# A change to a kernel

A Trainium2 kernel in raw Bass. Each change is traced through the code before it is run; then its result is given, and at the end why.

## The inputs

From the reference program:

~~~python
D_MODEL = 2048
BATCH = 1
SEQ = 512
DEPTH = 1
HEAD_DIM = 64
N_MIX_HEADS = D_MODEL // HEAD_DIM
MIX_WIDTH = N_MIX_HEADS * HEAD_DIM
A_HEADS = N_MIX_HEADS // 4
A_KV_HEADS = 2
A_WINDOW = 128
A_BLOCK = 128
B_HEADS = N_MIX_HEADS // 4
MOBA_BLOCK = 256
MOBA_TOPK = 3
MOBA_Q_CHUNK = 32
C_HEADS = N_MIX_HEADS - A_HEADS - B_HEADS
C_PATTERNS = ((128, 1), (512, 4), (2048, 16))
MEM_LEN = 256
X_HEADS = 4
X_HEAD_DIM = 128
X_WIDTH = X_HEADS * X_HEAD_DIM
D_FF = -(-8 * D_MODEL // (3 * 256)) * 256
EPS = 1e-5
SPLIT_WIDTHS = (A_HEADS * HEAD_DIM, A_KV_HEADS * HEAD_DIM, A_KV_HEADS * HEAD_DIM,
                B_HEADS * HEAD_DIM, B_HEADS * HEAD_DIM, B_HEADS * HEAD_DIM,
                C_HEADS * HEAD_DIM, C_HEADS * HEAD_DIM, C_HEADS * HEAD_DIM)
IN_WIDTH = sum(SPLIT_WIDTHS)
kernel_name = 'hybrid_swa_moba_dilated_trunk'
_drawn_inputs = setup_inputs
def setup_inputs(seed: int = 0) -> dict:
    key = jax.random.key(seed)
    ks = jax.random.split(key, 20)
    f32 = jnp.float32
    def w(k, fan_in, fan_out):
        return jax.random.normal(k, (DEPTH, fan_in, fan_out), f32) * fan_in ** -0.5
    def gain(k, n):
        return 1.0 + 0.02 * jax.random.normal(k, (DEPTH, n), f32)
    return {
        'x': jax.random.normal(ks[0], (BATCH, SEQ, D_MODEL), f32),
        'mem': jax.random.normal(ks[1], (BATCH, MEM_LEN, D_MODEL), f32),
        'norm_mix': gain(ks[2], D_MODEL),
        'w_in': w(ks[3], D_MODEL, IN_WIDTH),
        'sinks': 0.5 * jax.random.normal(ks[4], (DEPTH, A_HEADS), f32),
        'gain_a': gain(ks[5], A_HEADS * HEAD_DIM),
        'gain_b': gain(ks[6], B_HEADS * HEAD_DIM),
        'gain_c': gain(ks[7], C_HEADS * HEAD_DIM),
        'w_out': w(ks[8], MIX_WIDTH, D_MODEL),
        'norm_xattn': gain(ks[9], D_MODEL),
        'norm_mem': gain(ks[10], D_MODEL),
        'wq_x': w(ks[11], D_MODEL, X_WIDTH),
        'wk_x': w(ks[12], D_MODEL, X_WIDTH),
        'wv_x': w(ks[13], D_MODEL, X_WIDTH),
        'wo_x': w(ks[14], X_WIDTH, D_MODEL),
        'norm_ffn': gain(ks[15], D_MODEL),
        'w_gate': w(ks[16], D_MODEL, D_FF),
        'w_up': w(ks[17], D_MODEL, D_FF),
        'w_down': w(ks[18], D_FF, D_MODEL),
        'norm_final': 1.0 + 0.02 * jax.random.normal(ks[19], (D_MODEL,), f32),
    }
def setup_inputs(seed=0):
    import zlib
    import numpy as np
    out = dict(_drawn_inputs(seed))
    spreads = {}
    factors = {'sinks': 4.393,
     'gain_a': 7.423,
     'gain_b': 7.189,
     'gain_c': 5.29,
     'norm_xattn': 8.0,
     'norm_mem': 8.0,
     'norm_ffn': 4.946,
     'norm_final': 2.917}
    for name, (base, spread) in spreads.items():
        noise = np.random.default_rng([zlib.crc32(name.encode()), seed]).standard_normal(out[name].shape)
        drawn = base * np.exp(spread * noise) if base else spread * noise
        out[name] = __import__('jax').numpy.asarray(drawn.astype(out[name].dtype))
    for name, factor in factors.items():
        out[name] = (out[name] * factor).astype(out[name].dtype)
    return out
~~~

## The kernel

This version passes the check below. Parts that the changes do not touch are left out, as marked.

~~~python
from contextlib import ExitStack
import concourse.bass as bass
from concourse import mybir
F32 = mybir.dt.float32
F32R = mybir.dt.float32r
ACT = mybir.ActivationFunctionType
ALU = mybir.AluOpType
AX_X = mybir.AxisListType.X
P = 128
SEQ = 512
D_MODEL = 2048
KT = D_MODEL // P
TB = SEQ // P
HEAD_DIM = 64
# ... lines 15 to 19 left out
UT = 8
NJ = 4
CH = 4
# ... lines 23 to 25 left out
LOWEST = -3.0e38
B_PAIRS, C_PAIRS, A_PAIRS = 4, 8, 4
BC_PAIRS = B_PAIRS + C_PAIRS
PAIRS = BC_PAIRS + A_PAIRS
MIX_SCALE = HEAD_DIM ** -0.5
# ... lines 31 to 33 left out
Q_KA = Q_BC + BC_PAIRS
Q_VA = Q_KA + 1
Q_QA = Q_VA + 1
Q_OUT = Q_QA + 1
# ... lines 38 to 42 left out
G_MIX, G_OUT, G_X, G_MEM, G_FFN, G_FIN = (KT * n for n in range(6))
N_GAINS = 6 * KT
S_X, S_B, S_C, S_A, S_H1, S_MEM, S_H2, S_FIN = range(1, 9)
R_X, R_XCOL, R_B, R_C, R_A, R_H1, R_MEM, R_MEMCOL, R_H2, R_FIN = range(1, 11)
SLOT_X, SLOT_B, SLOT_C, SLOT_A, SLOT_H1, SLOT_MEM, SLOT_H2, SLOT_FIN = 0, 1, 0, 1, 0, 1, 0, 1
# ... lines 48 to 50 left out
        self.rows, self.cols, self.banks = rows, cols, banks
# ... lines 52 to 56 left out
    cols={0: (0, 0, 2), 1: (256, 1, 2), 2: (512, 2, 2), 3: (768, 3, 1)}, banks=2)
CAUSAL = Layout(
    rows=[(3, 0, 512, 0, 0), (2, 0, 384, 512, 128), (0, 0, 128, 896, 384), (1, 0, 256, 1024, 256)],
    cols={0: (0, 0, 4), 1: (512, 1, 3), 3: (896, 3, 1), 2: (1024, 2, 2)}, banks=3)
E_COLS = 1280
def build(nc, xT, memT, stream, gains, sinks, bias_table, identity, outT):
    with ExitStack() as ctx:
        def sb(stack, name, shape, dt=F32):
            return stack.enter_context(nc.sbuf_tensor(name, shape, dt))
        def sem(name):
            return ctx.enter_context(nc.semaphore(name))
        w_raw = sb(ctx, "w_raw", [P, NJ, UT * P])
        w_hi = sb(ctx, "w_hi", [P, NJ, UT * P], F32R)
        w_lo = sb(ctx, "w_lo", [P, NJ, UT * P], F32R)
        act_hi = sb(ctx, "act_hi", [P, KT, SEQ], F32R)
        act_lo = sb(ctx, "act_lo", [P, KT, SEQ], F32R)
        rstd = sb(ctx, "rstd", [P, SEQ])
        root = sb(ctx, "root", [P, SEQ])
        square_sum = sb(ctx, "square_sum", [P, 2, SEQ])
        squares = sb(ctx, "squares", [P, 2, SEQ])
        proj_raw = sb(ctx, "proj_raw", [P, SEQ])
        ident = sb(ctx, "ident", [P, P], F32R)
# ... lines 79 to 84 left out
        rstd_col = small[:, 5:9]
# ... lines 86 to 93 left out
        with ExitStack() as mixing:
# ... lines 95 to 102 left out
            v_hi = sb(mixing, "v_hi", [P, TB, P], F32R)
            v_lo = sb(mixing, "v_lo", [P, TB, P], F32R)
            bias = sb(mixing, "bias", [P, 2, SEQ])
            vo = sb(mixing, "vo", [P, PAIRS, SEQ])
# ... lines 107 to 131 left out
        ps = ctx.enter_context(nc.psum_tensor("ps", [P, 8, SEQ], F32))
# ... lines 133 to 135 left out
        w_used = [sem(f"w_used{j}") for j in range(NJ)]
# ... lines 137 to 140 left out
        x_again_landed = sem("x_again_landed")
        mem_landed = sem("mem_landed")
        bias_landed = [sem(f"bias_landed{n}") for n in range(2)]
# ... lines 144 to 151 stand in the diff
        out_squared = sem("out_squared")
        out_square_added = sem("out_square_added")
        norm_summed = sem("norm_summed")
        norm_root = sem("norm_root")
        norm_ready = sem("norm_ready")
        v_copied = sem("v_copied")
        v_hi_done = sem("v_hi_done")
        v_lo_done = sem("v_lo_done")
        proj_raw_done = sem("proj_raw_done")
# ... lines 161 to 166 stand in the diff
        scored = [[sem(f"scored{n}_{b}") for b in range(3)] for n in range(2)]
        max_taken = sem("max_taken")
# ... lines 169 to 175 left out
        turned = [[sem(f"turned{n}_{b}") for b in range(3)] for n in range(2)]
# ... lines 177 to 179 left out
        out_copied = [sem(f"out_copied{n}") for n in range(2)]
# ... lines 181 to 211 left out
        def passed(eng, semaphore, count):
            if not isinstance(count, int) or count > 0:
                eng.wait_ge(semaphore, count)
# ... lines 215 to 219 left out
        def k_event(pair):
            return 2 * min(pair, BC_PAIRS) + 1 if isinstance(pair, int) else 2 * pair + 1
        def q_event(pair):
            return BC_PAIRS + pair + 2 if isinstance(pair, int) and pair > BC_PAIRS else 2 * pair + 2
        def fill_quad(pair):
            return pair + (Q_BC + 1)
        def at(pair, n):
            return isinstance(pair, int) and pair == n
# ... lines 228 to 232 left out
        def head_bank(n, b):
            return 2 + 3 * n + b
# ... lines 235 to 249 left out
        def _(pool):
# ... lines 251 to 253 left out
            def load_bias(pair):
                for n in range(2):
                    if not isinstance(pair, int) or pair > 0:
                        pool.wait_ge(neg_ready[n], pair)
                    pool.dma_start(bias[:, n, :], bias_table[bass.ds(pair * 2 + n, 1)].rearrange("a p n -> (a p) n"))\
                        .then_inc(bias_landed[n], 16)
# ... lines 260 to 263 left out
            def add_squares(base, slot, width):
                for k in range(KT):
# ... lines 266 to 268 left out
                    nc.gpsimd.tensor_tensor(square_sum[:, slot, :width], square_sum[:, slot, :width],
                                            squares[:, k % 2, :width], ALU.add).then_inc(square_added, 1)
# ... lines 271 to 274 left out
            def add_out_squares(slot, pair):
                for n in range(2):
                    pool.wait_ge(out_copied[n], pair + 1)
                passed(pool, out_square_added, pair)
                nc.gpsimd.tensor_tensor(squares[:, 0, :], one(vo, pair), one(vo, pair), ALU.mult).then_inc(out_squared, 1)
                pool.wait_ge(out_squared, pair + 1)
                nc.gpsimd.tensor_tensor(square_sum[:, slot, :], square_sum[:, slot, :], squares[:, 0, :],
                                        ALU.add).then_inc(out_square_added, 1)
            load_bias(1)
            add_out_squares(SLOT_B, 0)
            with pool.Fori(1, B_PAIRS) as pair:
                load_bias(pair + 1)
                add_out_squares(SLOT_B, pair)
            clear_sum(SLOT_C, S_X, 2)
# ... lines 289 to 297 stand in the diff
            pool.wait_ge(act_lo_done, 2 * KT)
            pool.dma_start(mem_raw[:, :, :], memT.rearrange("(k p) n -> p k n", p=P)).then_inc(mem_landed, 16)
            clear_sum(SLOT_H1, S_C, 4)
# ... lines 301 to 307 left out
            pool.wait_ge(norm_ready, R_FIN)
            for n in range(KT):
                if out_engine[n] == 1:
                    pool.wait_ge(gained, n + 1)
                    nc.gpsimd.tensor_tensor(h[:, n, :], h[:, n, :], rstd[:, :], ALU.mult).then_inc(out_ready[1], 1)
        @block.scalar
        def _(act):
# ... lines 315 to 320 left out
            act.dma_start(proj_raw[:, 0:P], identity).then_inc(tables_landed, 16)
            def split(q, j):
                act.wait_ge(w_landed[j], q * 16 + 16)
                passed(act, w_used[j], q)
                nc.scalar.activation(w_hi[:, j, :], w_raw[:, j, :], ACT.Copy).then_inc(w_hi_done[j], 1)
            def scaled_hi(k, src, column):
                nc.scalar.activation(one(act_hi, k), src, ACT.Copy, scale=gain_col(column, k)).then_inc(act_hi_done, 1)
            def gain_col(column, k):
                if isinstance(k, int):
                    return gain[:, column + k:column + k + 1]
                return gain[:, bass.ds(k + column, 1)]
# ... lines 332 to 340 stand in the diff
                    act.wait_ge(proj_raw_done, k_event(pair))
                    nc.scalar.activation(k_twice[rows_of(n), n, :], proj_raw[rows_of(n), :], ACT.Copy)\
                        .then_inc(proj_hi_done[n], 1)
                for n in range(2):
                    last = nc.scalar.activation(k_twice[rows_of(1 - n), n, :], proj_raw[rows_of(n), :], ACT.Copy)
                last.then_inc(k_doubled, 1)
            def q_hi(pair):
                for n in range(2):
# ... lines 349 to 356 stand in the diff
                act.wait_ge(x_landed[u], 16)
                for k in (2 * u, 2 * u + 1):
# ... lines 359 to 362 left out
            nc.scalar.activation(ident[:, :], proj_raw[:, 0:P], ACT.Copy).then_inc(ident_set, 1)
            for u in range(2 * NJ, NJ * (Q_BC + 1) + 3):
# ... lines 365 to 368 left out
                if u < NJ * Q_BC + NJ and u % 8 == 3:
                    group = u // 8 - 1
                    act.wait_ge(w_used[3], 2 * group + 2)
                    act.wait_ge(norm_ready, R_XCOL)
                    for b in range(TB):
                        slots = vo[:, NJ * group:NJ * (group + 1), b * P:(b + 1) * P]
                        nc.scalar.activation(slots, ps[:, 4 * (group % 2) + b, :].rearrange("p (s n) -> p s n", n=P),
                                             ACT.Copy, scale=rstd_col[:, b:b + 1]).then_inc(v_copied, 1)
                if u == NJ * Q_BC + 5:
                    k_hi(0)
            q_hi(0)
            def stage_v(pair):
                if at(pair, 0):
                    act.wait_ge(v_copied, 3 * TB)
                else:
                    own_wait(act, pair)
                    act.wait_ge(mixed[1], pair)
# ... lines 386 to 397 stand in the diff
                    nc.scalar.activation(sink_exp[n], sink_arg[n], ACT.Exp)
                for i, _, w, c, _ in layout(pair).rows:
                    last = nc.scalar.activation(probs[n][:, c:c + w], probs[n][:, c:c + w], ACT.Exp,
                                                bias=neg_max[n][:, i:i + 1], accum_out=row_sum[n][:, i:i + 1])
                last.then_inc(exp_done[n], 1)
# ... lines 403 to 409 stand in the diff
                for i, _, w, c, _ in lay.rows:
                    last = nc.scalar.activation(probs_hi[:, c:c + w], probs[n][:, c:c + w], ACT.Copy,
                                                scale=row_inv[n][:, i:i + 1])
                last.then_inc(probs_hi_done[n], 1)
            def turned_hi(n, pair, lay=None):
                lay = lay or layout(pair)
                for b in range(lay.banks):
                    act.wait_ge(turned[n][b], pair + 1)
                    w = lay.widths[b]
                    nc.scalar.activation(probsT_hi[:, b * SEQ:b * SEQ + w], ps[:, head_bank(n, b), :w], ACT.Copy)\
                        .then_inc(pT_hi_done[n][b], 1)
            def copy_out(n, pair):
                own_wait(act, pair)
                act.wait_ge(mixed[n], pair + 1)
                rows = rows_of(n)
                dst = vo[rows, pair, :] if isinstance(pair, int) else \
# ... lines 426 to 493 stand in the diff
            def square_h(count, n):
                act.wait_ge(square_added, count - 1)
                nc.scalar.activation(squares[:, n % 2, :], h[:, n, :], ACT.Square).then_inc(squared, 1)
# ... lines 497 to 504 stand in the diff
                    own_wait(act, g)
                    act.wait_ge(h_added, g * 2 + (m + 1))
# ... lines 507 to 513 stand in the diff
                    act.wait_ge(w_used[k % NJ], Q_MEM + k // NJ)
                nc.scalar.activation(mem_hi[:, k % 4, :], mem_raw[:, k, :], ACT.Copy,
                                     scale=gain_col(G_MEM, k)).then_inc(mem_hi_done, 1)
# ... lines 517 to 519 left out
            out_quad(KT // 2 - 1, (0, 1, 2))
            act.wait_ge(w_used[3], Q_MEM)
# ... lines 522 to 529 left out
            def x_query_hi(n):
                act.wait_ge(xq_raw_done, n + 1)
                nc.scalar.activation(xq_hi[:, :], proj_raw[:, :], ACT.Copy).then_inc(xq_hi_done, 1)
# ... lines 533 to 538 left out
            for b in range(MB):
                nc.scalar.activation(vm_hi[:, b, :], ps[:, 6 + b, :], ACT.Copy,
                                     scale=rstd_col[:, b:b + 1]).then_inc(vm_hi_done, 1)
# ... lines 542 to 615 left out
        def _(dve):
            def split(q, j):
                dve.wait_ge(w_hi_done[j], q + 1)
                nc.vector.tensor_tensor(w_lo[:, j, :], w_raw[:, j, :], w_hi[:, j, :].bitcast(F32), ALU.subtract)\
                    .then_inc(w_lo_done[j], 1)
            def scaled_lo(event, k, src, column):
                dve.wait_ge(act_hi_done, event)
# ... lines 623 to 625 left out
            def invert(event, dst, src):
                dve.wait_ge(norm_root, event)
                nc.vector.reciprocal(dst, src).then_inc(norm_ready, 1)
# ... lines 629 to 634 left out
            def stage_v(pair):
                dve.wait_ge(v_hi_done, pair + 1)
                nc.vector.tensor_tensor(v_lo[:, :, :].rearrange("p b n -> p (b n)"), one(vo, pair),
                                        v_hi[:, :, :].rearrange("p b n -> p (b n)").bitcast(F32), ALU.subtract)\
# ... lines 639 to 657 stand in the diff
                                            k_twice[rows_of(n), n, :].bitcast(F32), ALU.subtract)\
                        .then_inc(proj_lo_done[n], 1)
# ... lines 660 to 666 stand in the diff
                                            q_both[rows_of(n), n, :].bitcast(F32), ALU.subtract)\
                        .then_inc(proj_lo_done[n], 1)
            for u in range(2 * NJ, NJ * (Q_BC + 1) + 3):
                split(u // NJ, u % NJ)
                if u == 9:
                    invert(R_X, rstd[:, :], root[:, :])
                    invert(R_XCOL, rstd_col, root_col)
                    dve.wait_ge(norm_ready, R_X)
# ... lines 675 to 677 left out
            def maxima(n, pair, with_sink):
                lay = layout(pair)
                landed = in_register(dve, pair * 16 + 16)
                count = in_register(dve, pair + 1)
                bank = -1
                col = 2 * (pair - BC_PAIRS) + n if with_sink else 0
                for m, (i, _, w, c, bias_at) in enumerate(lay.rows):
                    if c // SEQ != bank:
                        bank = c // SEQ
# ... lines 687 to 690 left out
                    first = sink[:, col:col + 1] if with_sink else LOWEST
# ... lines 692 to 701 left out
            def invert_sums(n, pair, with_sink):
                dve.wait_ge(exp_done[n], pair + 1)
                if with_sink:
                    nc.vector.tensor_tensor(row_sum[n], row_sum[n], sink_exp[n], ALU.add).then_inc(sink_added, 1)
                    dve.wait_ge(sink_added, 2 * (pair - BC_PAIRS) + n + 1)
                nc.vector.reciprocal(row_inv[n], row_sum[n]).then_inc(inv_done[n], 1)
            def normalized_lo(n, pair):
                dve.wait_ge(probs_hi_done[n], pair + 1)
                for i, _, w, c, _ in layout(pair).rows:
                    last = nc.vector.scalar_tensor_tensor(probs_lo[:, c:c + w], probs[n][:, c:c + w], row_inv[n][:, i:i + 1],
                                                          probs_hi[:, c:c + w].bitcast(F32), ALU.mult, ALU.subtract)
                last.then_inc(probs_lo_done[n], 1)
            def turned_lo(n, pair, lay=None):
                lay = lay or layout(pair)
                for b in range(lay.banks):
                    dve.wait_ge(pT_hi_done[n][b], pair + 1)
                    w = lay.widths[b]
# ... lines 719 to 802 stand in the diff
                nc.vector.scalar_tensor_tensor(mem_lo[:, k % 4, :], mem_raw[:, k, :], gain[:, G_MEM + k:G_MEM + k + 1],
                                               mem_hi[:, k % 4, :].bitcast(F32), ALU.mult, ALU.subtract)\
# ... lines 805 to 807 left out
            out_quad(KT // 2 - 1, (0, 1))
            for k in range(KT):
# ... lines 810 to 813 left out
                if k == 7:
                    invert(R_H1, rstd[:, :], root[:, :])
                    dve.wait_ge(norm_ready, R_H1)
            def x_query_raw(n):
                dve.wait_ge(w_used[2 * (n % 2) + 1], Q_XQ + n // 2 + 1)
# ... lines 819 to 946 left out
        def _(pe):
            def product(out, l_hi, l_lo, r_hi, r_lo, start, stop, **more):
                nc.tensor.matmul(out, l_hi, r_hi, start=start, stop=False, **more)
                nc.tensor.matmul(out, l_hi, r_lo, start=False, stop=False, **more)
                return nc.tensor.matmul(out, l_lo, r_hi, start=False, stop=stop, **more)
            def unit_ready(q, j):
                pe.wait_ge(w_lo_done[j], q + 1)
# ... lines 954 to 965 left out
            def sum_squares(sums, bank, width=SEQ, cols=None):
                last = nc.tensor.matmul(ps[:, bank, :width], ones[:, :], sums, start=True, stop=True)
                if cols:
                    col_bank, first, blocks = cols
                    for b in range(blocks):
                        last = nc.tensor.matmul(ps[:, col_bank, first + b:first + b + 1], sums[:, b * P:(b + 1) * P],
                                                ones[:, 0:1], start=True, stop=True)
                last.then_inc(norm_summed, 1)
            for group in range(3):
# ... lines 975 to 978 left out
                for u in range(2 * NJ):
# ... lines 980 to 985 left out
                    for b in range(TB):
                        for t in range(2):
# ... lines 988 to 990 left out
                            tok = slice(b * P, (b + 1) * P)
                            cols = slice(t * SEQ, (t + 1) * SEQ)
# ... lines 993 to 1000 left out
            def scores(n, pair, lay):
# ... lines 1002 to 1004 left out
                for m, (i, first_key, w, c, _) in enumerate(lay.rows):
# ... lines 1006 to 1008 left out
                    tok = slice(i * P, (i + 1) * P)
# ... lines 1010 to 1015 left out
            def turn(n, pair, lay):
# ... lines 1017 to 1025 left out
                for x, (dst, src) in enumerate(blocks):
# ... lines 1027 to 1030 left out
                    if x == len(blocks) - 1 or blocks[x + 1][0] // SEQ != b:
                        last.then_inc(turned[n][b], 1)
            def mix(n, pair, lay):
                out = ps[:, head_bank(n, 2), :]
                if lay.banks < 3:
                    pe.wait_ge(out_copied[n], pair)
                    if pair == BC_PAIRS:
                        pe.wait_ge(norm_root, (R_B, R_C)[n])
                for b in reversed(range(lay.banks)):
                    pe.wait_ge(pT_lo_done[n][b], pair + 1)
                order = sorted(lay.cols)
                for j in order:
                    c, i0, count = lay.cols[j]
                    w = count * P
                    last = product(out[:, i0 * P:i0 * P + w], v_hi[:, j, :], v_lo[:, j, :],
# ... lines 1046 to 1130 stand in the diff
                    pe.wait_ge(h_added, KT)
                    pe.wait_ge(square_added, 2 * KT)
                    sum_squares(square_sum[:, SLOT_H1, :], 0)
                unit_ready(Q_MEM + k // NJ, j)
                pe.wait_ge(mem_lo_done, k + 1)
                m = k % 4
                for n in range(X_HEADS):
                    cols = slice(n * P, (n + 1) * P)
                    product(ps[:, 2 + n, :MEM_LEN], w_hi[:, j, cols], w_lo[:, j, cols], mem_hi[:, m, :], mem_lo[:, m, :],
                            k == 0, k == KT - 1)
                for b in range(MB):
                    tok = slice(b * P, (b + 1) * P)
                    last = product(ps[:, 6 + b, :], mem_hi[:, m, tok], mem_lo[:, m, tok], w_hi[:, j, X_HEADS * P:],
                                   w_lo[:, j, X_HEADS * P:], k == 0, k == KT - 1)
                last.then_inc(w_used[j], 1)
            def x_query(n, halves=(0, 1)):
                if n == 1:
                    pe.wait_ge(norm_root, R_MEMCOL)
# ... lines 1149 to 1152 left out
            def x_scores(n):
                pe.wait_ge(xq_lo_done, n + 1)
                pe.wait_ge(km_lo_done, X_HEADS)
                for i in range(TB):
                    tok = slice(i * P, (i + 1) * P)
# ... lines 1158 to 1167 left out
            def x_mix(n):
# ... lines 1169 to 1172 left out
                cols = slice(n * P, (n + 1) * P)
# ... lines 1174 to 1194 left out
            def narrow_quads(q, r_hi, r_lo, slot, added):
                for u in range(2 * NJ):
# ... lines 1197 to 1199 left out
                    for m in range(2):
                        for k in range(CH):
                            cols = slice((m * CH + k) * P, (m * CH + k + 1) * P)
# ... lines 1203 to 1254 left out
        return np.concatenate(parts, axis=1)
# ... lines 1256 to 1258 left out
    at, parts = 0, []
# ... lines 1260 to 1262 left out
    qa, ka, va, qb, kb, vb, qc, kc, vc = parts
    heads = [x for p in range(A_PAIRS) for x in (p, p + A_PAIRS)]
    qa = qa.reshape(D_MODEL, 2 * A_PAIRS, HEAD_DIM)[:, heads].reshape(D_MODEL, a_w)
    units = []
# ... lines 1267 to 1324 left out
~~~

## The check

Each version is built for the chip and then run in the instruction-level simulator with its race detector on. The run must end, and the outputs must be finite and agree with the reference within bounds. A version can fail by a data race, a semaphore race, a deadlock, NaN or inf, wrong values, a read of memory that it has not written, or a refusal by the build. The simulator fills memory that was never written with NaN and refuses most reads of bytes that still belong to an earlier tile.

## Change 1, to the kernel above

~~~diff
--- before.py
+++ after.py
@@ -144,8 +144,9 @@
         consts_set = sem("consts_set")
         act_hi_done = sem("act_hi_done")
         act_lo_done = sem("act_lo_done")
-        out_scaled = sem("out_scaled")
+        out_scaled_a = sem("out_scaled_a")
         out_scaled_b = sem("out_scaled_b")
+        out_scaled_c = sem("out_scaled_c")
         squared = sem("squared")
         square_added = sem("square_added")
         square_sum_clear = sem("square_sum_clear")
@@ -161,6 +162,8 @@
         proj_hi_done = [sem(f"proj_hi_done{n}") for n in range(2)]
         proj_lo_done = [sem(f"proj_lo_done{n}") for n in range(2)]
         k_doubled = sem("k_doubled")
+        va_raw_done = sem("va_raw_done")
+        va_turned = sem("va_turned")
         xq_raw_done = sem("xq_raw_done")
         xq_hi_done = sem("xq_hi_done")
         xq_lo_done = sem("xq_lo_done")
@@ -289,9 +292,16 @@
             with pool.Fori(B_PAIRS, BC_PAIRS) as pair:
                 load_bias(pair + 1)
                 add_out_squares(SLOT_C, pair)
+            load_bias(BC_PAIRS + 1)
             clear_sum(SLOT_A, S_B, 3)
+            def scale_outs(done, event, inverse, first, count):
+                pool.wait_ge(norm_ready, event)
+                for t in range(first, first + count):
+                    nc.gpsimd.tensor_tensor(vo[:, t, :], vo[:, t, :], inverse, ALU.mult).then_inc(done, 1)
+            scale_outs(out_scaled_b, R_B, root[:, :], 0, B_PAIRS)
+            scale_outs(out_scaled_c, R_C, squares[:, 1, :], B_PAIRS, C_PAIRS)
             for pair in range(BC_PAIRS, PAIRS):
-                if pair + 1 < PAIRS:
+                if BC_PAIRS < pair < PAIRS - 1:
                     load_bias(pair + 1)
                 add_out_squares(SLOT_A, pair)
             pool.dma_start(h[:, :, :], xT.rearrange("(k p) n -> p k n", p=P)).then_inc(x_again_landed, 16)
@@ -332,9 +342,9 @@
             def square(count, src, width=SEQ):
                 passed(act, square_added, count - 1)
                 nc.scalar.activation(squares[:, count % 2, :width], src, ACT.Square).then_inc(squared, 1)
-            def take_root(summed, event, dst, src, n_features):
+            def take_root(summed, event, dst, src, n_features, inverted=None):
                 act.wait_ge(norm_summed, summed)
-                passed(act, norm_ready, event - 1)
+                passed(act, norm_ready, event - 1 if inverted is None else inverted)
                 nc.scalar.activation(dst, src, ACT.Sqrt, bias=eps, scale=1.0 / n_features).then_inc(norm_root, 1)
             def k_hi(pair):
                 for n in range(2):
@@ -349,8 +359,6 @@
                     act.wait_ge(proj_raw_done, q_event(pair))
                     nc.scalar.activation(q_both[rows_of(n), n, :], proj_raw[rows_of(n), :], ACT.Copy)\
                         .then_inc(proj_hi_done[n], 1)
-            def turn_count(pair, b):
-                return pair + 1
             act.wait_ge(gains_landed, 16)
             for u in range(2 * NJ):
                 split(u // NJ, u % NJ)
@@ -386,12 +394,10 @@
                 nc.scalar.activation(v_hi[:, :, :].rearrange("p b n -> p (b n)"), one(vo, pair), ACT.Copy)\
                     .then_inc(v_hi_done, 1)
             def stage_va():
-                act.wait_ge(w_used[1], Q_VA + 1)
+                act.wait_ge(va_turned, 1)
                 act.wait_ge(mixed[1], BC_PAIRS)
-                for b in range(TB):
-                    last = nc.scalar.activation(v_hi[:, b, :], ps[:, 1, b * P:(b + 1) * P], ACT.Copy,
-                                                scale=rstd_col[:, b:b + 1])
-                last.then_inc(v_hi_done, 1)
+                nc.scalar.activation(v_hi[:, :, :].rearrange("p b n -> p (b n)"), ps[:, 1, :], ACT.Copy)\
+                    .then_inc(v_hi_done, 1)
             def exponentials(n, pair, with_sink):
                 act.wait_ge(neg_ready[n], pair + 1)
                 if with_sink:
@@ -403,7 +409,7 @@
             def normalized_hi(n, pair):
                 lay = layout(pair)
                 if n == 1:
-                    act.wait_ge(turned[0][lay.banks - 1], turn_count(pair, lay.banks - 1))
+                    act.wait_ge(turned[0][lay.banks - 1], pair + 1)
                 else:
                     passed(act, turned[1][1], pair)
                 act.wait_ge(inv_done[n], pair + 1)
@@ -426,68 +432,75 @@
                     vo[rows, bass.ds(pair, 1), :].rearrange("p a n -> p (a n)")
                 nc.scalar.activation(dst, ps[rows, head_bank(n, 2), :], ACT.Copy).then_inc(out_copied[n], 1)
             def out_hi(t):
-                if C_PAIRS <= t < BC_PAIRS:
+                if t < C_PAIRS:
+                    act.wait_ge(out_scaled_c, t + 1)
+                elif t < BC_PAIRS:
                     act.wait_ge(out_scaled_b, t - C_PAIRS + 1)
                 else:
-                    act.wait_ge(out_scaled, t + 1 if t < C_PAIRS else t + 1 - B_PAIRS)
+                    act.wait_ge(out_scaled_a, t - BC_PAIRS + 1)
                 scaled_hi(t, vo[:, OUT_ORDER[t], :], G_OUT)
             def cycle(pair):
                 f = fill_quad(pair)
-                first, a = at(pair, 0), isinstance(pair, int) and pair >= BC_PAIRS
-                before = pair - 1
-                if not first:
-                    turned_hi(1, before)
-                    copy_out(1, before)
-                if not a:
-                    stage_v(pair)
-                exponentials(0, pair, a)
+                if not at(pair, 0):
+                    turned_hi(1, pair - 1)
+                    copy_out(1, pair - 1)
+                stage_v(pair)
+                exponentials(0, pair, False)
                 normalized_hi(0, pair)
-                if not (at(pair, PAIRS - 1) or at(pair, PAIRS - 2)):
-                    split(Q_QA if at(pair, BC_PAIRS + 1) else f, 3)
-                exponentials(1, pair, a)
-                if not a or pair == BC_PAIRS:
-                    split(f + 1, 0)
-                    split(f + 1, 1)
-                    if a:
-                        stage_va()
-                        take_root(S_B, R_B, root[:, :], ps[:, 4, :], B_PAIRS * P)
-                    else:
-                        k_hi(pair + 1)
-                    turned_hi(0, pair)
-                    normalized_hi(1, pair)
-                    split(f + 1, 2)
+                split(f, 3)
+                exponentials(1, pair, False)
+                split(f + 1, 0)
+                split(f + 1, 1)
+                turned_hi(0, pair)
+                normalized_hi(1, pair)
+                k_hi(pair + 1)
+                split(f + 1, 2)
+                copy_out(0, pair)
+                q_hi(pair + 1)
+            def last_cycle(m):
+                pair = BC_PAIRS + m
+                turned_hi(1, pair - 1)
+                for t in {2: range(4), 3: range(C_PAIRS, BC_PAIRS)}.get(m, ()):
+                    if t % 4 == 0:
+                        act.wait_ge(w_used[2 if t < UT else 3], Q_QA + 1)
+                    out_hi(t)
+                copy_out(1, pair - 1)
+                exponentials(0, pair, True)
+                normalized_hi(0, pair)
+                if m < 2:
+                    split(Q_VA + m, 3)
+                if m == 2:
+                    for t in range(4, C_PAIRS):
+                        out_hi(t)
+                exponentials(1, pair, True)
+                if m == 0:
+                    take_root(S_B, R_B, root[:, :], ps[:, 4, :], B_PAIRS * P)
+                    take_root(S_C, R_C, squares[:, 1, :], ps[:, 7, :], C_PAIRS * P, R_B - 1)
+                early, late = ((Q_QA, 0), (Q_OUT, 0), (Q_OUT, 2), (Q_OUT + 1, 0))[m], \
+                    ((Q_QA, 1), (Q_OUT, 1), (Q_OUT, 3), (Q_OUT + 1, 1))[m]
+                split(*early)
+                turned_hi(0, pair)
+                if m == 0:
+                    stage_va()
+                normalized_hi(1, pair)
+                if m == 0:
+                    split(*late)
+                    split(Q_QA, 2)
                     copy_out(0, pair)
-                    if a:
-                        act.wait_ge(out_scaled_b, B_PAIRS)
-                        take_root(S_C, R_C, root[:, :], ps[:, 7, :], C_PAIRS * P)
                     q_hi(pair + 1)
-                elif pair < PAIRS - 1:
-                    j = 2 * (pair - BC_PAIRS - 1)
-                    split(Q_OUT, j)
-                    turned_hi(0, pair)
-                    normalized_hi(1, pair)
-                    split(Q_OUT, j + 1)
-                    q_hi(pair + 1)
+                else:
+                    if m < 3:
+                        q_hi(pair + 1)
                     copy_out(0, pair)
-                else:
-                    for t in range(4):
-                        out_hi(t)
-                    turned_hi(0, pair)
-                    normalized_hi(1, pair)
-                    for t in range(4, 8):
-                        out_hi(t)
-                    split(Q_OUT + 1, 0)
-                    copy_out(0, pair)
-                    split(Q_OUT + 1, 1)
+                    split(*late)
             cycle(0)
             with act.Fori(1, BC_PAIRS) as pair:
                 cycle(pair)
-            for pair in range(BC_PAIRS, PAIRS):
-                cycle(pair)
+            for m in range(A_PAIRS):
+                last_cycle(m)
             turned_hi(1, PAIRS - 1)
             copy_out(1, PAIRS - 1)
-            for t in range(C_PAIRS, BC_PAIRS):
-                out_hi(t)
+            act.wait_ge(out_scaled_b, B_PAIRS)
             take_root(S_A, R_A, root[:, :], ps[:, 5, :], A_PAIRS * P)
             for t in range(BC_PAIRS, PAIRS):
                 out_hi(t)
@@ -497,8 +510,7 @@
             def out_quad(g, units):
                 q = g + (Q_OUT + 1)
                 for j in units:
-                    if j < 3:
-                        split(q, j)
+                    split(q, j)
                 for m in range(2):
                     if m:
                         split(q, 3)
@@ -507,7 +519,10 @@
                     act.wait_ge(square_added, g * 2 + (KT + m - 1))
                     nc.scalar.activation(squares[:, m, :], one(h, g * 2 + m), ACT.Square).then_inc(squared, 1)
             out_quad(0, (2,))
-            with act.Fori(1, KT // 2 - 1) as g:
+            for j in range(2):
+                split(Q_OUT + 2, j)
+            out_quad(1, (2,))
+            with act.Fori(2, KT // 2 - 1) as g:
                 out_quad(g, (0, 1, 2))
             def mem_part(k):
                 if k >= 4:
@@ -639,19 +654,17 @@
                     .then_inc(v_lo_done, 1)
             def stage_va():
                 dve.wait_ge(v_hi_done, BC_PAIRS + 1)
-                for b in range(TB):
-                    last = nc.vector.scalar_tensor_tensor(v_lo[:, b, :], ps[:, 1, b * P:(b + 1) * P], rstd_col[:, b:b + 1],
-                                                          v_hi[:, b, :].bitcast(F32), ALU.mult, ALU.subtract)
-                last.then_inc(v_lo_done, 1)
+                nc.vector.tensor_tensor(v_lo[:, :, :].rearrange("p b n -> p (b n)"), ps[:, 1, :],
+                                        v_hi[:, :, :].rearrange("p b n -> p (b n)").bitcast(F32), ALU.subtract)\
+                    .then_inc(v_lo_done, 1)
             def proj_scaled(event, q, j, bank, scale):
                 dve.wait_ge(w_used[j], q + 1)
                 for n in range(2):
                     passed(dve, proj_lo_done[n], event - 1)
-                nc.vector.scalar_tensor_tensor(proj_raw[:, :], ps[:, bank, :], scale, rstd[:, :], ALU.mult, ALU.mult)\
-                    .then_inc(proj_raw_done, 1)
+                return nc.vector.scalar_tensor_tensor(proj_raw[:, :], ps[:, bank, :], scale, rstd[:, :], ALU.mult, ALU.mult)
             def key(pair, q, bank=1):
                 e = k_event(pair)
-                proj_scaled(e, q, 1, bank, 1.0)
+                proj_scaled(e, q, 1, bank, 1.0).then_inc(proj_raw_done, 1)
                 for n in range(2):
                     dve.wait_ge(proj_hi_done[n], e)
                     nc.vector.tensor_tensor(k_lo[rows_of(n), :], proj_raw[rows_of(n), :],
@@ -660,7 +673,7 @@
             def query(pair, q, j=3, bank=0):
                 e = q_event(pair)
                 dve.wait_ge(k_doubled, min(pair, BC_PAIRS) + 1 if isinstance(pair, int) else pair + 1)
-                proj_scaled(e, q, j, bank, MIX_SCALE)
+                proj_scaled(e, q, j, bank, MIX_SCALE).then_inc(proj_raw_done, 1)
                 for n in range(2):
                     dve.wait_ge(proj_hi_done[n], e)
                     nc.vector.tensor_tensor(q_both[rows_of(1 - n), n, :], proj_raw[rows_of(n), :],
@@ -719,84 +732,86 @@
                     nc.vector.tensor_tensor(probsT_lo[:, b * SEQ:b * SEQ + w], ps[:, head_bank(n, b), :w],
                                             probsT_hi[:, b * SEQ:b * SEQ + w].bitcast(F32), ALU.subtract)\
                         .then_inc(pT_lo_done[n][b], 1)
-            def scale_outs(event, done, first, count):
-                dve.wait_ge(norm_root, event)
-                nc.vector.reciprocal(root[:, :], root[:, :]).then_inc(norm_ready, 1)
-                dve.wait_ge(norm_ready, event)
-                for t in range(first, first + count):
-                    nc.vector.tensor_tensor(vo[:, t, :], vo[:, t, :], root[:, :], ALU.mult).then_inc(done, 1)
             def out_lo(t):
                 scaled_lo(KT + t + 1, t, vo[:, OUT_ORDER[t], :], G_OUT)
             def cycle(pair):
                 f = fill_quad(pair)
-                first, a = at(pair, 0), isinstance(pair, int) and pair >= BC_PAIRS
-                if not first:
+                if not at(pair, 0):
                     turned_lo(1, pair - 1)
-                maxima(0, pair, a)
-                if not a:
-                    stage_v(pair)
-                maxima(1, pair, a)
-                invert_sums(0, pair, a)
+                maxima(0, pair, False)
+                stage_v(pair)
+                maxima(1, pair, False)
+                invert_sums(0, pair, False)
                 normalized_lo(0, pair)
-                if not (at(pair, PAIRS - 1) or at(pair, PAIRS - 2)):
-                    split(Q_QA if at(pair, BC_PAIRS + 1) else f, 3)
-                invert_sums(1, pair, a)
-                if not a or pair == BC_PAIRS:
-                    split(f + 1, 0)
-                    split(f + 1, 1)
-                    if a:
-                        stage_va()
-                    else:
-                        key(pair + 1, f)
-                    turned_lo(0, pair)
-                    normalized_lo(1, pair)
-                    split(f + 1, 2)
-                    if a:
-                        scale_outs(R_B, out_scaled_b, 0, B_PAIRS)
-                    query(pair + 1, f)
-                elif pair < PAIRS - 1:
-                    j = 2 * (pair - BC_PAIRS - 1)
-                    split(Q_OUT, j)
-                    turned_lo(0, pair)
-                    normalized_lo(1, pair)
-                    split(Q_OUT, j + 1)
-                    query(pair + 1, Q_QA, j + 1, BC_PAIRS + 2 - pair)
-                    if pair == BC_PAIRS + 1:
-                        scale_outs(R_C, out_scaled, B_PAIRS, C_PAIRS)
+                split(f, 3)
+                invert_sums(1, pair, False)
+                split(f + 1, 0)
+                split(f + 1, 1)
+                turned_lo(0, pair)
+                normalized_lo(1, pair)
+                key(pair + 1, f)
+                split(f + 1, 2)
+                query(pair + 1, f)
+            def last_cycle(m):
+                pair = BC_PAIRS + m
+                turned_lo(1, pair - 1)
+                for t in {2: range(4), 3: range(C_PAIRS, BC_PAIRS)}.get(m, ()):
+                    out_lo(t)
+                maxima(0, pair, True)
+                maxima(1, pair, True)
+                invert_sums(0, pair, True)
+                normalized_lo(0, pair)
+                if m < 2:
+                    split(Q_VA + m, 3)
+                if m == 2:
+                    for t in range(4, C_PAIRS):
+                        out_lo(t)
+                invert_sums(1, pair, True)
+                if m == 0:
+                    proj_scaled(q_event(pair) + 1, Q_VA, 1, 1, 1.0).then_inc(va_raw_done, 1)
+                early, late = ((Q_QA, 0), (Q_OUT, 0), (Q_OUT, 2), (Q_OUT + 1, 0))[m], \
+                    ((Q_QA, 1), (Q_OUT, 1), (Q_OUT, 3), (Q_OUT + 1, 1))[m]
+                split(*early)
+                turned_lo(0, pair)
+                if m == 0:
+                    stage_va()
+                normalized_lo(1, pair)
+                if m == 0:
+                    invert(R_B, root[:, :], root[:, :])
+                    invert(R_C, squares[:, 1, :], squares[:, 1, :])
+                    split(*late)
+                    split(Q_QA, 2)
+                    query(pair + 1, Q_VA)
                 else:
-                    for t in range(4):
-                        out_lo(t)
-                    turned_lo(0, pair)
-                    normalized_lo(1, pair)
-                    for t in range(4, 8):
-                        out_lo(t)
-                    split(Q_OUT + 1, 0)
-                    split(Q_OUT + 1, 1)
+                    if m < 3:
+                        query(pair + 1, Q_QA, 2 * m - 1, 2 - m)
+                    split(*late)
             cycle(0)
             with dve.Fori(1, BC_PAIRS) as pair:
                 cycle(pair)
-            for pair in range(BC_PAIRS, PAIRS):
-                cycle(pair)
+            for m in range(A_PAIRS):
+                last_cycle(m)
             turned_lo(1, PAIRS - 1)
-            for t in range(C_PAIRS, BC_PAIRS):
-                out_lo(t)
-            dve.wait_ge(out_scaled, C_PAIRS)
-            scale_outs(R_A, out_scaled, BC_PAIRS, A_PAIRS)
+            invert(R_A, root[:, :], root[:, :])
+            dve.wait_ge(norm_ready, R_A)
+            for t in range(BC_PAIRS, PAIRS):
+                nc.vector.tensor_tensor(vo[:, t, :], vo[:, t, :], root[:, :], ALU.mult).then_inc(out_scaled_a, 1)
             for t in range(BC_PAIRS, PAIRS):
                 out_lo(t)
             def add_to_h(n, bank):
                 nc.vector.tensor_tensor(one(h, n), ps[:, bank, :], one(h, n), ALU.add).then_inc(h_added, 1)
             dve.wait_ge(x_again_landed, 16)
-            def out_quad(g, units):
+            def out_quad(g, units, banks=(0, 1)):
                 q = g + Q_OUT
                 for j in units:
                     split(q + 1, j)
                 for m in range(2):
                     dve.wait_ge(w_used[2 + m], q + 1)
-                    add_to_h(g * 2 + m, m)
+                    add_to_h(g * 2 + m, banks[m])
                     split(q + 1, 2 + m)
-            out_quad(0, ())
-            with dve.Fori(1, KT // 2 - 1) as g:
+            out_quad(0, (), (1, 0))
+            out_quad(1, (0, 1), (2, 3))
+            with dve.Fori(2, KT // 2 - 1) as g:
                 out_quad(g, (0, 1))
             def mem_part(k):
                 dve.wait_ge(mem_hi_done, k + 1)
@@ -1046,85 +1061,74 @@
                                    probsT_hi[:, c:c + w], probsT_lo[:, c:c + w], j == order[0], j == order[-1],
                                    skip_group_check=True)
                 last.then_inc(mixed[n], 1)
-            def attend(pair, fill, between=(None, None)):
+            def run(halves):
+                for q, j, bank, half, tiles, event in halves:
+                    feature_unit(q, j, bank, half, event, tiles)
+            def attend(pair, fill, before_turn=None, after_turn=None):
                 lay = layout(pair)
-                def run(part):
-                    for q, j, bank, half, tiles in fill[part]:
-                        feature_unit(q, j, bank, half, tiles=tiles)
-                run(0) if not callable(fill[0]) else fill[0]()
+                pe.wait_ge(proj_raw_done, k_event(pair))
+                run(fill[0])
                 scores(0, pair, lay)
                 if not at(pair, 0):
                     mix(1, pair - 1, layout(pair - 1))
                 scores(1, pair, lay)
-                run(1) if not callable(fill[1]) else fill[1]()
-                if between[0]:
-                    between[0]()
+                run(fill[1])
+                if before_turn:
+                    before_turn()
                 turn(0, pair, lay)
-                run(2) if not callable(fill[2]) else fill[2]()
-                if between[1]:
-                    between[1]()
+                if after_turn:
+                    after_turn()
+                run(fill[2])
                 pe.wait_ge(v_lo_done, min(pair, BC_PAIRS) + 1 if isinstance(pair, int) else pair + 1)
                 mix(0, pair, lay)
-                run(3) if not callable(fill[3]) else fill[3]()
+                run(fill[3])
                 turn(1, pair, lay)
             FRONT, BACK = range(UT // 2), range(UT // 2, UT)
             def bc_fill(pair):
                 q = fill_quad(pair)
-                halves = [(q, j, 1 - j // 2, j % 2, tiles) for j in range(NJ) for tiles in (FRONT, BACK)]
+                halves = [(q, j, 1 - j // 2, j % 2, tiles, None) for j in range(NJ) for tiles in (FRONT, BACK)]
                 return halves[:1], halves[1:4], halves[4:6], halves[6:]
             attend(0, bc_fill(0))
             with pe.Fori(1, BC_PAIRS) as pair:
                 attend(pair, bc_fill(pair))
-            def va_part(parts):
-                def run():
-                    for u, tiles in parts:
-                        if tiles[0] == 0:
-                            unit_ready(Q_VA, u)
-                        for t in tiles:
-                            k = UT * u + t
-                            for b in range(TB):
-                                tok = slice(b * P, (b + 1) * P)
-                                cols = slice(t * P, (t + 1) * P)
-                                last = product(ps[:, 1, tok], act_hi[:, k, tok], act_lo[:, k, tok], w_hi[:, u, cols],
-                                               w_lo[:, u, cols], k == 0 and b == 0, k == KT - 1, skip_group_check=True)
-                        if tiles[-1] == UT - 1:
-                            last.then_inc(w_used[u], 1)
-                return run
-            def sum_outs(slot, pairs, bank):
-                def run():
-                    pe.wait_ge(out_square_added, pairs)
-                    pe.wait_ge(out_copied[bank // 7], BC_PAIRS)
-                    sum_squares(square_sum[:, slot, :], bank)
-                return run
-            def q_halves(q, j, bank):
-                return [(q, j + half, bank, half, tiles) for half in range(2) for tiles in (FRONT, BACK)]
-            halves = q_halves(Q_VA, 2, 0)
-            attend(BC_PAIRS, (va_part([(0, FRONT)]), va_part([(0, BACK), (1, FRONT), (1, BACK)]), halves[:2], halves[2:]),
-                   (sum_outs(SLOT_B, B_PAIRS, 4), sum_outs(SLOT_C, BC_PAIRS, 7)))
-            for pair in (BC_PAIRS + 1, BC_PAIRS + 2):
-                m = pair - BC_PAIRS - 1
-                halves = q_halves(Q_QA, 2 * m, 1 - m)
-                attend(pair, (halves[:1], halves[1:3], halves[3:], ()))
-            def out_part(*parts):
-                def run():
-                    for m, tiles in parts:
-                        feature_unit(Q_OUT, m, m, 0, KT, tiles)
-                return run
-            attend(PAIRS - 1, ((), out_part((0, FRONT), (1, FRONT)), out_part((0, BACK)), out_part((1, BACK))))
+            def turn_va():
+                pe.wait_ge(va_raw_done, 1)
+                for b in range(TB):
+                    last = nc.tensor.transpose(ps[:, 1, b * P:(b + 1) * P], proj_raw[:, b * P:(b + 1) * P],
+                                               ident[:, :].bitcast(F32))
+                last.then_inc(va_turned, 1)
+            def sum_outs():
+                for slot, count, n in ((SLOT_B, B_PAIRS, 0), (SLOT_C, BC_PAIRS, 1)):
+                    pe.wait_ge(out_square_added, count)
+                    pe.wait_ge(out_copied[n], BC_PAIRS)
+                    sum_squares(square_sum[:, slot, :], head_bank(n, 2))
+            def halves_of(q, j, bank, half, event=None):
+                return [(q, j, bank, half, tiles, event) for tiles in (FRONT, BACK)]
+            va = halves_of(Q_VA, 0, 1, 0) + halves_of(Q_VA, 1, 1, 1)
+            attend(BC_PAIRS, (va[:1], va[1:], halves_of(Q_VA, 2, 0, 0), halves_of(Q_VA, 3, 0, 1)), sum_outs, turn_va)
+            q2 = halves_of(Q_QA, 0, 1, 0) + halves_of(Q_QA, 1, 1, 1)
+            q3 = halves_of(Q_QA, 2, 0, 0) + halves_of(Q_QA, 3, 0, 1)
+            attend(BC_PAIRS + 1, (q2[:1], q2[1:3], q2[3:] + q3[:1], q3[1:2]))
+            over_c = [halves_of(Q_OUT, m, 1 - m, 0, KT) for m in range(2)]
+            over_ba = [halves_of(Q_OUT, 2 + m, 1 - m, 1, KT) for m in range(2)]
+            attend(BC_PAIRS + 2, (q3[2:3], q3[3:] + over_c[0][:1], over_c[0][1:], ()))
+            pe.wait_ge(proj_raw_done, q_event(PAIRS - 1))
+            attend(PAIRS - 1, (over_c[1][:1], over_c[1][1:] + over_ba[0][:1], over_ba[1][:1], ()))
             mix(1, PAIRS - 1, WINDOWED)
-            def out_quad(g):
-                q = g + Q_OUT
+            feature_unit(Q_OUT + 1, 0, 2, 0)
+            pe.wait_ge(out_square_added, PAIRS)
+            sum_squares(square_sum[:, SLOT_A, :], 5)
+            feature_unit(Q_OUT + 1, 1, 3, 0)
+            for m in range(2):
+                run([over_ba[m][1]])
+            for m in range(2):
+                feature_unit(Q_OUT + 1, 2 + m, 2 + m, 1)
+            with pe.Fori(2, KT // 2) as g:
                 for half in range(2):
                     for m in range(2):
                         if half == 0:
                             pe.wait_ge(h_added, g * 2 + (m - 1))
-                        feature_unit(q, 2 * half + m, m, half)
-            pe.wait_ge(out_square_added, PAIRS)
-            sum_squares(square_sum[:, SLOT_A, :], 5)
-            for m in range(2):
-                feature_unit(Q_OUT, 2 + m, m, 1, KT)
-            with pe.Fori(1, KT // 2) as g:
-                out_quad(g)
+                        feature_unit(g + Q_OUT, 2 * half + m, m, half)
             for k in range(KT):
                 j = k % NJ
                 if k == NJ:
~~~

### Trace

1. Hunks in order.
 - Semaphores: `out_scaled` splits into `_a` and `_c`; `va_raw_done` and `va_turned` are new.
 - Pool: `load_bias(13)` moves ahead. `scale_outs` now runs here, for B with `root` (vo 0..3) and for C with `squares[:, 1, :]` (vo 4..11).
 - ACT: `take_root` gains `inverted`; `turn_count` goes; `stage_va` reads bank 1 after `va_turned`; `out_hi` waits are renamed; `cycle` is reordered with `k_hi` after `normalized_hi(1)`; `last_cycle(m)` covers pairs 12..15; `out_quad(1)` is peeled.
 - DVE: `stage_va` becomes a subtraction; `proj_scaled` returns its instruction; `cycle` and `last_cycle` mirror ACT; A scaling is inline; `out_quad` takes banks.
 - PE: `attend` waits on `k_event(pair)`; `turn_va` is new and `sum_outs` is rewritten; Q_OUT units use banks 1 and 0, Q_OUT+1 uses banks 2 and 3; the loop starts at g=2.

2. Reordered `cycle`, bank 1. DVE now runs `key(pair + 1, f)` after `normalized_lo(1, pair)`, so `turn(1, pair)` no longer implies that bank 1 was read. Can the next fill overwrite it? `attend` opens with `pe.wait_ge(proj_raw_done, k_event(pair))`. Pair 0 waits for 1, pair 1 for 3, pair 12 for 25; key(p) is increment 2p+1. That wait closes it. Bank 0 is next written in `fill[2]`, after `scores`, which needs the new query operands; the query's wait line inside `scores` is left out.

3. Does the reorder hang? ACT `k_hi(pair + 1)` needs DVE's key. Key needs `w_used[1]` (PE `fill[1]`, before `turn(0)`) and DVE's own `normalized_lo(1)`, which needs ACT `normalized_hi(1)`, issued before `k_hi`. ACT `split(f + 1, 2)` needs unit 2 used, in `fill[2]`, before `mix(0)`. The query needs `w_used[3]`, from `fill[3]`, after `mix(0)`; nothing PE waits for there comes later on ACT or DVE. No cycle.

4. VA, pair 12. Units Q_VA 0 and 1 go through `feature_unit` with halves 0 and 1 into bank 1, giving features by tokens. The old code took k = UT*u+t from the same 128-column tiles, so the weight layout agrees. `proj_scaled(27, Q_VA, 1, 1, 1.0)` waits `w_used[1]` and `proj_lo_done` 26, then scales by `rstd`. `turn_va` waits `va_raw_done` and transposes four 128-column blocks, giving [token, feature], the shape of `v_hi[:, b, :]`. `va_raw_done` keeps `proj_raw_done` unshifted: query 13 is still event 27.

5. Are `proj_raw` and bank 1 safe around VA? The VA write follows query 12, whose lo parts waited for ACT's hi copies. Query 13 overwrites `proj_raw` after DVE `stage_va`, which waited `v_hi_done` 13, which followed `va_turned`. Bank 1 is next written by q2 in `attend(13)`, after PE's `v_lo_done` wait of 13. Both transpose operands are F32 with the bitcast identity, and the output is F32 PSUM. The DVE subtraction has one PSUM input, within the rule the Trainium skill's PSUM page states.

6. Roots. PE `sum_outs` writes banks 4 and 7 after `out_copied` 12 on each. ACT takes R_B into `root`, then R_C into `squares[:, 1, :]`, both with norm_ready at least 2. DVE inverts after norm_root 3 and 4, making norm_ready 3 and 4. Pool waits 3 then 4. `mix(0, 12)` waits norm_root R_B=3 before bank 4; `mix(1, 12)` waits R_C=4 before bank 7.

7. Who else touches `squares[:, 1, :]` or `root`? `add_out_squares` uses slot 0 only. ACT's later `out_quad` writes slot 1 after `out_hi` waited `out_scaled_c` 8. `root` is rewritten for R_A after `act.wait_ge(out_scaled_b, B_PAIRS)`. Closed for both.

8. Bias. `load_bias(13)` waits neg_ready 13, reached by maxima of pair 12, which precede everything Pool feeds. The loop loads 14 at pair 13 and 15 at pair 14; no load repeats. Maxima 14 need load 14, after the scalings and `add_out_squares(12)`. That needs `copy_out(1, 12)`, at the start of ACT `last_cycle(1)`. Load 15 follows `add_out_squares(13)`, needing `copy_out(1, 13)` in `last_cycle(2)`, behind out_hi 0..3. Those need `out_scaled_c`, already issued on Pool. No cycle. Successive loads on one semaphore are separated by maxima waiting for the former.

9. Splits. Order is Q_VA 3; Q_QA 0,1,2; Q_QA 3; Q_OUT 0,1; Q_OUT 2,3; Q_OUT+1 0,1; then 2,3; then Q_OUT+2 0,1,2,3. ACT and DVE agree and each slot advances by one. Each needs its prior use: (Q_OUT,1) needs Q_QA unit 1, in `fill[2]` of attend 13; (Q_OUT,3) needs Q_QA unit 3, in `fill[1]` of attend 14; (Q_OUT+1,1) needs over_c[1], in `fill[1]` of attend 15. All precede what PE then waits for.

10. Overwriting `act_hi`/`act_lo` while Q_QA reads them. Tiles 0..7 are read last by Q_QA unit 2; ACT waits `w_used[2]` at t=0. Tiles 8..11 wait `w_used[3]` at t=8. DVE follows through `act_hi_done`. out_hi and out_lo run in the same order 0..15, so events KT+t+1 match. PE's over_c FRONT at attend 14 needs tiles 0..3, issued at the start of m=2; over_ba FRONT needs 8..11, at the start of m=3.

11. Banks at the tail. Query 14 is q2 in bank 1 (j=1, bank 1); query 15 is q3 in bank 0 (j=3, bank 0), matching `2 * m - 1, 2 - m`. over_c[0] enters bank 1 after scores of pair 14. over_c[1] enters bank 0 before scores of pair 15; is query 15 done? `pe.wait_ge(proj_raw_done, q_event(PAIRS - 1))` waits 29, which is query 15. It needs Q_QA unit 3, finished in attend 14.

12. Banks 2 and 3 get Q_OUT+1 after `mix(0, 15)` waited `pT_lo_done[0]`, the last readers there. S_A goes to bank 5 after mix(1, 15) waited its turned copies. `out_quad(0, (), (1, 0))` reads h0 from bank 1 and h1 from bank 0; `out_quad(1, ..., (2, 3))` matches. At g=2 PE waits h_added 3 and 4, at least the needed 2 and 1; at g=3 it waits 5 and 6, and the last trip g=7 waits 13 and 14, exactly the previous pair. The mem product reuses banks 2 and 3 far later.

13. `probsT_hi` is shared. `turned_hi(1, pair-1)` follows `copy_out(0, pair-1)`, which waited `mixed[0]`; `turned_hi(0, pair)` follows `copy_out(1, pair-1)`. This holds in all four `last_cycle` trips, although `q_hi` now precedes `copy_out(0)` for m=1,2: those queries finish from `fill[2]` and `fill[1]`, before `mix(0)`.

14. `feature_unit` is left out; the old positional call with `KT, tiles` confirms the argument order, and `None` as the event is taken as its unset value, which no printed line shows.

15. Every place traced closes. The riskiest new access is over_c[1] into bank 0 ahead of the last scores; the wait on `q_event(PAIRS - 1)` closes it. The next is `squares[:, 1, :]` holding the C inverse, closed by the `out_scaled_c` waits. The forecast is a pass, with residual doubt in the unprinted bodies of `feature_unit`, `scores` and `own_wait`.

Verdict before the run: it passes the check (chance of passing: 84 in 100).

### Result

The version passed the check.

## Why change 1 passed

A near version failed with a data race:

~~~text
PsumBankConflict: PSUM bank conflict (core 0): PE WRITE(ps) and the earlier DVE READ(ps) both use PSUM bank 1, partitions 0-31, and nothing orders them: the earlier instruction is DVE instruction #91 and engine PE is only synchronized with DVE instructions through #90.
[cut]
~~~

From that version to this one:

~~~diff
--- before.py
+++ after.py
@@ -1067,4 +1067,5 @@
             def attend(pair, fill, before_turn=None, after_turn=None):
                 lay = layout(pair)
+                pe.wait_ge(proj_raw_done, k_event(pair))
                 run(fill[0])
                 scores(0, pair, lay)
~~~

It could most easily have broken where DVE `cycle` moves `key(pair + 1, f)` behind `normalized_lo(1, pair)`. `key` reads bank 1 through `ps[:, bank, :]` into `proj_raw`. The old order put that read before the lo parts that PE needs for `turn(1, pair)`, so it was likely covered by the wait there, which is left out. After the move that wait no longer covers it, and without the new line the next `attend` opens with `run(fill[0])`, whose first unit writes bank 1 (`1 - j // 2` at j=0) before `scores` can wait for anything.

`pe.wait_ge(proj_raw_done, k_event(pair))` closes this. The bank read in `key(p)` makes increment 2p+1 as it completes, so the waits of 1, 3, up to 25 for pair 12 match.

The near version lacks only that line. Its message names a PE write and a DVE read of bank 1, with PE synchronised through #90 and the read at #91. Likely #90 is the last `normalized_lo` instruction and #91 the first read of `key`. The rule comes from the message and from the Trainium skill's PSUM page: two engines on one bank and quadrant must be ordered. That page says the chip raises an error and does not stall; no chip run is shown.

The trace in hindsight. The forecast was right. Step 2 decided it: it named the moved `key`, bank 1 and the wait, and its counts 1, 3 and 25 recompute. One word of step 13 is false: `q_hi` does not only now precede `copy_out(0)` for m=1,2, since the old `cycle` already ran `q_hi(pair + 1)` before `copy_out(0, pair)` for pairs 13 and 14; its conclusion stands. Steps 2 and 11 rest partly on the query wait inside `scores`, and step 14 on the unprinted `feature_unit`; the pass settles these for the simulator. Step 15 ranked over_c[1] into bank 0 as the riskiest access, while the near run shows the bank 1 refill of step 2 failing once its wait is gone. Removing the `q_event(PAIRS - 1)` wait was not run. The counts 27 for VA, 29 for query 15, and 13 and 14 for the last trip also hold.

To carry over. When a PSUM read moves behind the instruction whose completion another engine waits for, check that what the next writer of that bank waits on covers the moved read itself, such as an increment made by that read or by a later compute instruction of its engine, with the count worked out per pair.
